# Holding the GLA sample-phase TensorE instructions behind chosen products of a later projection group

A Trainium2 kernel in Tile, reviewed for correctness before it was run.

## The reference

~~~python
import jax, jax.numpy as jnp
from jax import lax
import numpy as np
D_MODEL = 2048
BATCH = 1
SEQ = 256
DEPTH = 2
DEC_BATCH = 8
DEC_SEQ = 8
PAST_LEN = 2048
PAGE_SIZE = 128
N_AB_LAYERS = (DEPTH + 1) // 2
N_LRU_LAYERS = DEPTH // 2
CONV_W = 4
H_A = 8
DK_A = 128
DV_A = 128
H_B = 4
DK_B = 128
DV_B = 256
GLA_LOWRANK = 16
GLA_NORMALIZER = 16.0
W_LRU = D_MODEL
LRU_BLOCKS = 16
LRU_BW = W_LRU // LRU_BLOCKS
LRU_C = 8.0
CHUNK_A = 64
CHUNK_B = 16
KA = H_A * DK_A
VA = H_A * DV_A
KB = H_B * DK_B
VB = H_B * DV_B
AB_IN = 2 * KA + VA + 2 * H_A + VA + 2 * KB + VB + GLA_LOWRANK + VB
AB_OUT = VA + VB
EPS = 1e-6
kernel_name = 'hybrid_gdn_gla_rglru_step'
def _rmsnorm(x, g):
    xf = x.astype(jnp.float32)
    y = xf * lax.rsqrt(jnp.mean(xf * xf, axis=-1, keepdims=True) + EPS)
    return (y * g.astype(jnp.float32)).astype(x.dtype)
def _l2norm(x):
    xf = x.astype(jnp.float32)
    return xf * lax.rsqrt(jnp.sum(xf * xf, axis=-1, keepdims=True) + EPS)
def _causal_conv(x, buf, w, b=None):
    K = w.shape[0]
    T = x.shape[1]
    xp = jnp.concatenate([buf.astype(x.dtype), x], axis=1)
    y = xp[:, 0:T] * w[0]
    for j in range(1, K):
        y = y + xp[:, j:j + T] * w[j]
    if b is not None:
        y = y + b
    return y, xp[:, T:]
def _to_chunks(a, C):
    B, T = a.shape[0], a.shape[1]
    N = -(-T // C)
    a = jnp.pad(a, [(0, 0), (0, N * C - T)] + [(0, 0)] * (a.ndim - 2))
    a = a.reshape((B, N, C) + a.shape[2:])
    return jnp.transpose(a, (1, 0, 3, 2) + tuple(range(4, a.ndim)))
def _from_chunks(o, T):
    N, B, H, C, D = o.shape
    return jnp.transpose(o, (1, 0, 3, 2, 4)).reshape(B, N * C, H, D)[:, :T]
def _gated_delta_rule(q, k, v, g, beta, S0):
    T = q.shape[1]
    DV = v.shape[-1]
    C = min(CHUNK_A, T)
    q, k, v, g, beta = [_to_chunks(a.astype(jnp.float32), C) for a in (q, k, v, g, beta)]
    G = jnp.cumsum(g, axis=-1)
    incl = jnp.tril(jnp.ones((C, C), bool))
    strict = jnp.tril(jnp.ones((C, C), bool), -1)
    diff = G[..., :, None] - G[..., None, :]
    decay = jnp.where(incl, jnp.exp(jnp.where(incl, diff, 0.0)), 0.0)
    kb = k * beta[..., None]
    A = jnp.where(strict, jnp.einsum('nbhid,nbhjd->nbhij', kb, k) * decay, 0.0)
    rhs = jnp.concatenate([v * beta[..., None], kb * jnp.exp(G)[..., None]], axis=-1)
    sol = lax.linalg.triangular_solve(A + jnp.eye(C, dtype=jnp.float32), rhs,
                                      left_side=True, lower=True, unit_diagonal=True)
    u, w = sol[..., :DV], sol[..., DV:]
    qk = jnp.einsum('nbhid,nbhjd->nbhij', q, k) * decay
    qg = q * jnp.exp(G)[..., None]
    def step(S, inp):
        qg_c, k_c, u_c, w_c, G_c, qk_c = inp
        v_new = u_c - jnp.einsum('bhck,bhkv->bhcv', w_c, S)
        o = jnp.einsum('bhck,bhkv->bhcv', qg_c, S) + jnp.einsum('bhij,bhjv->bhiv', qk_c, v_new)
        g_last = G_c[..., -1]
        k_dec = k_c * jnp.exp(g_last[..., None] - G_c)[..., None]
        S = S * jnp.exp(g_last)[..., None, None] + jnp.einsum('bhck,bhcv->bhkv', k_dec, v_new)
        return S, o
    S, o = lax.scan(step, S0.astype(jnp.float32), (qg, k, u, w, G, qk))
    return _from_chunks(o, T), S
def _gla(q, k, v, gk, S0):
    T = q.shape[1]
    C = min(CHUNK_B, T)
    q, k, v, gk = [_to_chunks(a.astype(jnp.float32), C) for a in (q, k, v, gk)]
    Bc = jnp.cumsum(gk, axis=-2)
    incl = jnp.tril(jnp.ones((C, C), bool))
    qg = q * jnp.exp(Bc)
    A = jnp.where(incl, jnp.einsum('nbhik,nbhjk->nbhij', qg, k * jnp.exp(-Bc)), 0.0)
    intra = jnp.einsum('nbhij,nbhjv->nbhiv', A, v)
    def step(S, inp):
        qg_c, k_c, v_c, B_c, intra_c = inp
        o = jnp.einsum('bhck,bhkv->bhcv', qg_c, S) + intra_c
        b_last = B_c[..., -1, :]
        k_dec = k_c * jnp.exp(b_last[..., None, :] - B_c)
        S = S * jnp.exp(b_last)[..., None] + jnp.einsum('bhck,bhcv->bhkv', k_dec, v_c)
        return S, o
    S, o = lax.scan(step, S0.astype(jnp.float32), (qg, k, v, Bc, intra))
    return _from_chunks(o, T), S
def _ab_split_points():
    sizes = [2 * KA + VA, H_A, H_A, VA, KB, KB, VB, GLA_LOWRANK, VB]
    return [int(s) for s in np.cumsum(sizes)[:-1]]
def _ab_mixer(x, S_a, conv_a, S_b, w_in, conv_w, a_log, dt_bias, norm_a, w_lr, b_lr, norm_b, w_out):
    B, T, _ = x.shape
    f32 = jnp.float32
    proj = jnp.einsum('btd,de->bte', x, w_in)
    qkv, b_raw, a_raw, z_a, q_b, k_b, v_b, lr_b, z_b = jnp.split(proj, _ab_split_points(), axis=-1)
    qkv, new_conv_a = _causal_conv(qkv, conv_a, conv_w)
    qkv = jax.nn.silu(qkv)
    q_a, k_a, v_a = jnp.split(qkv, [KA, 2 * KA], axis=-1)
    q_a = _l2norm(q_a.reshape(B, T, H_A, DK_A)) * (DK_A ** -0.5)
    k_a = _l2norm(k_a.reshape(B, T, H_A, DK_A))
    v_a = v_a.reshape(B, T, H_A, DV_A)
    beta = jax.nn.sigmoid(b_raw.astype(f32))
    g = -jnp.exp(a_log.astype(f32)) * jax.nn.softplus(a_raw.astype(f32) + dt_bias.astype(f32))
    o_a, S_a_new = _gated_delta_rule(q_a, k_a, v_a, g, beta, S_a)
    o_a = _rmsnorm(o_a.astype(x.dtype), norm_a) * jax.nn.silu(z_a.reshape(B, T, H_A, DV_A))
    q_b = q_b.reshape(B, T, H_B, DK_B) * (DK_B ** -0.5)
    k_b = k_b.reshape(B, T, H_B, DK_B)
    v_b = v_b.reshape(B, T, H_B, DV_B)
    gk = jax.nn.log_sigmoid((jnp.einsum('btr,rk->btk', lr_b, w_lr) + b_lr).astype(f32)) / GLA_NORMALIZER
    o_b, S_b_new = _gla(q_b, k_b, v_b, gk.reshape(B, T, H_B, DK_B), S_b)
    o_b = _rmsnorm(o_b.astype(x.dtype), norm_b) * jax.nn.silu(z_b.reshape(B, T, H_B, DV_B))
    o = jnp.concatenate([o_a.reshape(B, T, VA), o_b.reshape(B, T, VB)], axis=-1)
    return jnp.einsum('bte,ed->btd', o, w_out), S_a_new, new_conv_a, S_b_new
def _lru_mixer(x, h0, conv_buf, w_in, conv_w, conv_b, w_a, b_a, w_x, b_x, lam, w_out, reset_first):
    B, T, _ = x.shape
    f32 = jnp.float32
    xb, gate = jnp.split(jnp.einsum('btd,de->bte', x, w_in), 2, axis=-1)
    xc, new_buf = _causal_conv(xb, conv_buf, conv_w, conv_b)
    xh = xc.reshape(B, T, LRU_BLOCKS, LRU_BW)
    r = jax.nn.sigmoid((jnp.einsum('btnc,ncd->btnd', xh, w_a).reshape(B, T, W_LRU) + b_a).astype(f32))
    i = jax.nn.sigmoid((jnp.einsum('btnc,ncd->btnd', xh, w_x).reshape(B, T, W_LRU) + b_x).astype(f32))
    log_a = -LRU_C * r * jax.nn.softplus(-lam.astype(f32))
    a = jnp.exp(log_a)
    mult = jnp.sqrt(-jnp.expm1(2.0 * log_a))
    if reset_first:
        mult = mult.at[:, 0].set(1.0)
    bx = mult * i * xc.astype(f32)
    def step(h, inp):
        a_t, b_t = inp
        h = a_t * h + b_t
        return h, h
    hT, hs = lax.scan(step, h0.astype(f32), (jnp.swapaxes(a, 0, 1), jnp.swapaxes(bx, 0, 1)))
    y = jnp.swapaxes(hs, 0, 1).astype(x.dtype) * jax.nn.silu(gate)
    return jnp.einsum('btw,wd->btd', y, w_out), hT, new_buf
def _trunk(x, st_delta, st_dconv, st_gla, st_lru, st_lconv, ab_norm, ab_w_in, ab_conv_w, ab_a_log,
           ab_dt_bias, ab_norm_a, ab_gla_w_lr, ab_gla_b_lr, ab_norm_b, ab_w_out, lru_norm, lru_w_in,
           lru_conv_w, lru_conv_b, lru_w_a, lru_b_a, lru_w_x, lru_b_x, lru_lambda, lru_w_out,
           final_norm, reset_first):
    n_delta, n_dconv, n_gla, n_lru, n_lconv = [], [], [], [], []
    for l in range(DEPTH):
        j = l // 2
        if l % 2 == 0:
            h = _rmsnorm(x, ab_norm[j])
            y, sa, ca, sb = _ab_mixer(h, st_delta[j], st_dconv[j], st_gla[j], ab_w_in[j], ab_conv_w[j],
                                      ab_a_log[j], ab_dt_bias[j], ab_norm_a[j], ab_gla_w_lr[j],
                                      ab_gla_b_lr[j], ab_norm_b[j], ab_w_out[j])
            n_delta.append(sa)
            n_dconv.append(ca)
            n_gla.append(sb)
        else:
            h = _rmsnorm(x, lru_norm[j])
            y, hl, cl = _lru_mixer(h, st_lru[j], st_lconv[j], lru_w_in[j], lru_conv_w[j], lru_conv_b[j],
                                   lru_w_a[j], lru_b_a[j], lru_w_x[j], lru_b_x[j], lru_lambda[j],
                                   lru_w_out[j], reset_first)
            n_lru.append(hl)
            n_lconv.append(cl)
        x = x + y
    return (_rmsnorm(x, final_norm), jnp.stack(n_delta), jnp.stack(n_dconv), jnp.stack(n_gla),
            jnp.stack(n_lru), jnp.stack(n_lconv))
def setup_inputs(seed: int = 0) -> dict:
    key = jax.random.key(seed)
    ks = iter(jax.random.split(key, 32))
    f32 = jnp.float32
    def nrm(shape, scale):
        return jax.random.normal(next(ks), shape, f32) * scale
    NA, NL = N_AB_LAYERS, N_LRU_LAYERS
    out_scale = 0.5
    x_prompt = nrm((BATCH, SEQ, D_MODEL), 1.0)
    x_sample = nrm((DEC_BATCH, DEC_SEQ, D_MODEL), 1.0)
    state_delta = nrm((NA, DEC_BATCH, H_A, DK_A, DV_A), DK_A ** -0.5)
    state_delta_conv = nrm((NA, DEC_BATCH, CONV_W - 1, 2 * KA + VA), 1.0)
    state_gla = nrm((NA, DEC_BATCH, H_B, DK_B, DV_B), 0.1)
    state_lru = nrm((NL, DEC_BATCH, W_LRU), 0.5)
    state_lru_conv = nrm((NL, DEC_BATCH, CONV_W - 1, W_LRU), 1.0)
    ab_norm = 1.0 + nrm((NA, D_MODEL), 0.02)
    ab_w_in = nrm((NA, D_MODEL, AB_IN), D_MODEL ** -0.5)
    ab_conv_w = nrm((NA, CONV_W, 2 * KA + VA), CONV_W ** -0.5)
    ab_a_log = jnp.log(jax.random.uniform(next(ks), (NA, H_A), f32, 1.0, 16.0))
    dt = jnp.exp(jax.random.uniform(next(ks), (NA, H_A), f32, float(np.log(1e-3)), float(np.log(1e-1))))
    ab_dt_bias = dt + jnp.log(-jnp.expm1(-dt))
    ab_norm_a = 1.0 + nrm((NA, DV_A), 0.02)
    ab_gla_w_lr = nrm((NA, GLA_LOWRANK, KB), GLA_LOWRANK ** -0.5)
    ab_gla_b_lr = nrm((NA, KB), 0.01)
    ab_norm_b = 1.0 + nrm((NA, DV_B), 0.02)
    ab_w_out = nrm((NA, AB_OUT, D_MODEL), AB_OUT ** -0.5 * out_scale)
    lru_norm = 1.0 + nrm((NL, D_MODEL), 0.02)
    lru_w_in = nrm((NL, D_MODEL, 2 * W_LRU), D_MODEL ** -0.5)
    lru_conv_w = nrm((NL, CONV_W, W_LRU), CONV_W ** -0.5)
    lru_conv_b = nrm((NL, W_LRU), 0.01)
    lru_w_a = nrm((NL, LRU_BLOCKS, LRU_BW, LRU_BW), LRU_BW ** -0.5)
    lru_b_a = nrm((NL, W_LRU), 0.01)
    lru_w_x = nrm((NL, LRU_BLOCKS, LRU_BW, LRU_BW), LRU_BW ** -0.5)
    lru_b_x = nrm((NL, W_LRU), 0.01)
    u = jax.random.uniform(next(ks), (NL, W_LRU), f32, 0.9, 0.999)
    s = u ** (1.0 / LRU_C)
    lru_lambda = jnp.log(s) - jnp.log1p(-s)
    lru_w_out = nrm((NL, W_LRU, D_MODEL), W_LRU ** -0.5 * out_scale)
    final_norm = 1.0 + nrm((D_MODEL,), 0.02)
    return {'x_prompt': x_prompt, 'x_sample': x_sample,
            'state_delta': state_delta, 'state_delta_conv': state_delta_conv, 'state_gla': state_gla,
            'state_lru': state_lru, 'state_lru_conv': state_lru_conv,
            'ab_norm': ab_norm, 'ab_w_in': ab_w_in, 'ab_conv_w': ab_conv_w, 'ab_a_log': ab_a_log,
            'ab_dt_bias': ab_dt_bias, 'ab_norm_a': ab_norm_a, 'ab_gla_w_lr': ab_gla_w_lr,
            'ab_gla_b_lr': ab_gla_b_lr, 'ab_norm_b': ab_norm_b, 'ab_w_out': ab_w_out,
            'lru_norm': lru_norm, 'lru_w_in': lru_w_in, 'lru_conv_w': lru_conv_w, 'lru_conv_b': lru_conv_b,
            'lru_w_a': lru_w_a, 'lru_b_a': lru_b_a, 'lru_w_x': lru_w_x, 'lru_b_x': lru_b_x,
            'lru_lambda': lru_lambda, 'lru_w_out': lru_w_out, 'final_norm': final_norm}
def reference(x_prompt, x_sample, state_delta, state_delta_conv, state_gla, state_lru, state_lru_conv,
              ab_norm, ab_w_in, ab_conv_w, ab_a_log, ab_dt_bias, ab_norm_a, ab_gla_w_lr, ab_gla_b_lr,
              ab_norm_b, ab_w_out, lru_norm, lru_w_in, lru_conv_w, lru_conv_b, lru_w_a, lru_b_a,
              lru_w_x, lru_b_x, lru_lambda, lru_w_out, final_norm):
    weights = (ab_norm, ab_w_in, ab_conv_w, ab_a_log, ab_dt_bias, ab_norm_a, ab_gla_w_lr, ab_gla_b_lr,
               ab_norm_b, ab_w_out, lru_norm, lru_w_in, lru_conv_w, lru_conv_b, lru_w_a, lru_b_a,
               lru_w_x, lru_b_x, lru_lambda, lru_w_out, final_norm)
    Bp = x_prompt.shape[0]
    f32 = jnp.float32
    z_delta = jnp.zeros((N_AB_LAYERS, Bp, H_A, DK_A, DV_A), f32)
    z_dconv = jnp.zeros((N_AB_LAYERS, Bp, CONV_W - 1, 2 * KA + VA), x_prompt.dtype)
    z_gla = jnp.zeros((N_AB_LAYERS, Bp, H_B, DK_B, DV_B), f32)
    z_lru = jnp.zeros((N_LRU_LAYERS, Bp, W_LRU), f32)
    z_lconv = jnp.zeros((N_LRU_LAYERS, Bp, CONV_W - 1, W_LRU), x_prompt.dtype)
    y_prompt, p_delta, p_dconv, p_gla, p_lru, p_lconv = _trunk(
        x_prompt, z_delta, z_dconv, z_gla, z_lru, z_lconv, *weights, True)
    y_sample, s_delta, s_dconv, s_gla, s_lru, s_lconv = _trunk(
        x_sample, state_delta, state_delta_conv, state_gla, state_lru, state_lru_conv, *weights, False)
    return (y_prompt, y_sample, p_delta, p_dconv, p_gla, p_lru, p_lconv,
            s_delta, s_dconv, s_gla, s_lru, s_lconv)
_drawn_inputs = setup_inputs
def setup_inputs(seed=0):
    import zlib
    import numpy as np
    out = dict(_drawn_inputs(seed))
    spreads = {}
    factors = {'ab_norm_a': 27.199,
     'ab_gla_b_lr': 8.0,
     'ab_norm_b': 31.427,
     'lru_norm': 2.743,
     'lru_b_a': 37.626,
     'lru_b_x': 24.082,
     'final_norm': 7.971,
     'lru_conv_b': 3.117}
    for name, (base, spread) in spreads.items():
        noise = np.random.default_rng([zlib.crc32(name.encode()), seed]).standard_normal(out[name].shape)
        drawn = base * np.exp(spread * noise) if base else spread * noise
        out[name] = __import__('jax').numpy.asarray(drawn.astype(out[name].dtype))
    for name, factor in factors.items():
        out[name] = (out[name] * factor).astype(out[name].dtype)
    return out
~~~

## The kernel before

This version passed the check below.

Parts that the change does not touch are left out, as marked.

~~~python
from contextlib import ExitStack
import concourse.bass as bass
import concourse.tile as tile
from concourse import mybir
from concourse._compat import with_exitstack
F32 = mybir.dt.float32
F32R = mybir.dt.float32r
U32 = mybir.dt.uint32
AF = mybir.ActivationFunctionType
OP = mybir.AluOpType
PSUM = bass.MemoryType.PSUM
P = 128
D = 2048
KT = D // P
TP = 256
TS = 64
NT = TP + TS
NB = 8
EPS = 1e-6
HA = 8
HB = 4
C_QKV, C_B, C_A, C_ZA = 0, 3072, 3080, 3088
C_QB, C_KB, C_VB, C_LR, C_ZB = 4112, 4624, 5136, 6160, 6176
XW = 3 + TP + NB * 11
XA = TP + 9 * 11
LAG = 0
ENG = ()
WARM = 7
NEAR = 8
HP = 10
HE = 50
KEPT = 8
NA0 = 2
NA1 = 1
NA2 = 4
NA3 = 0
QS = 128 ** -0.5
HELD = {}
WAITS = {
    "row_rstd.1": 1, "row_rstd.2": 9, "row_rstd.3": 1, "margins.1": 33, "margins.2": 0, "conv_state_out.1": 0,
    "conv_state_out.2": 0, "later_g.1": 7, "evac_conv_a_evac_taps.1": 9, "evac_conv_a_evac_taps.2": 0,
    "small_work.1": 0, "small_work.2": 2, "small_work.3": 24, "quad_a.1": 2, "quad_a.2": 8, "quad_a.3": 0,
    "quad_a.4": 0, "quad_a.5": 0,  "quad_a.7": 9, "invert32.1": 18, "invert32.2": 15,
    "invert32.4": 2, "invert32.5": 8, "invert.1": 1, "invert.2": 2, "invert.3": 0,
    "quad_out.1": 10, "quad_out.2": 5, "quad_out.3": 0, "quad_b.1": 19, "quad_b.2": 4, "quad_b.3": 2,
    "quad_b.4": 1, "quad_b.5": 2, "quad_b.6": 7, "quad_b.7": 2, "quad_b.8": 0, "delta_half.1": 0,
    "delta_sample.1": 8, "delta_sample.2": 0, "delta_sample.6": 8, "delta_sample.7": 4, "delta_sample.8": 1,
    "delta_sample.4": 8, "delta_sample.5": 4, "gla_out.1": 3, "gla_decays.1": 12, "gla_decays.2": 7,
    "gla_decays.3": 5, "gla_decays.4": 1, "gla_decays.5": 3, "gla_decays.6": 3, "gla_decays.7": 6, "gla.1": 0,
    "gla.2": 5, "gla.3": 3, "gla.4": 11, "gla.5": 11, "evac_gate_apply.1": 14, "evac_gate_apply.2": 3, "evac_res_sumsq.1": 0,
    "evac_res_sumsq.2": 31, "evac_res_sumsq.3": 3, "evac_res_sumsq.4": 13, "evac_lru_evac_taps.1": 5, "evac_lru_evac_taps.2": 13,
# ... lines 52 to 66 left out
def hybrid_step(ctx, tc, x_cols, x_rows, w_head, w_dense, w_small, w_lr, w_gate, par_a, par_b, par_c, gains, last_gain,
# ... lines 68 to 71 left out
    bt_d = nc.dram_tensor("bt_scratch", (4, P, P), F32, kind="Internal").ap()
    bd_d = nc.dram_tensor("bd_scratch", (16, 4, 32, 32), F32, kind="Internal").ap()
    xd_d = nc.dram_tensor("xd_scratch", (16, 4, 32, 32), F32, kind="Internal").ap()
    kt_d = nc.dram_tensor("kt_scratch", (4, 32, 4, P), F32, kind="Internal").ap()
    wv_d = nc.dram_tensor("wv_scratch", (4, 32, 4, P), F32, kind="Internal").ap()
    vk_d = nc.dram_tensor("vk_scratch", (2, 32, 4, 3 * P), F32, kind="Internal").ap()
    xt_d = nc.dram_tensor("xt_scratch", (4, P, P), F32, kind="Internal").ap()
    const = ctx.enter_context(tc.tile_pool(name="const", bufs=1))
    wpool = ctx.enter_context(tc.tile_pool(name="wpool", bufs=1))
    xpool = ctx.enter_context(tc.tile_pool(name="xpool", bufs=1))
    opool = ctx.enter_context(tc.tile_pool(name="opool", bufs=1))
    psum = ctx.enter_context(tc.tile_pool(name="psum", bufs=1, space=PSUM))
    def bank(name):
        return psum.tile([P, 512], F32, name=name, tag="bg", bufs=4)
    def bank4(name):
        return psum.tile([P, 4, P], F32, name=name, tag="bg", bufs=4)
# ... lines 88 to 97 left out
    def advance(queue):
# ... lines 99 to 104 left out
        return False
    marks, held = [], {}
    def behind(i):
        tc.add_manual_dep(i.ins, marks[-1].name, mybir.DependencyInfo(
            mybir.DependencyClass.NoSync, mybir.DependencyReason.DATA), reason="issue_after")
    def order(i, j):
        tc.add_manual_dep(i.ins, getattr(j, "ins", j).name, mybir.DependencyInfo(
            mybir.DependencyClass.NoSync, mybir.DependencyReason.DATA), reason="issue_after")
    def slot(n_lo=1):
        traced = nc.cur_bb.bb.instructions
        k0 = len(traced)
        slot0(n_lo)
        if len(marks) > LAG:
            m = marks[-1 - LAG]
            for i in traced[k0:]:
                if i.engine.name in ENG:
                    tc.add_manual_dep(i, m.name, mybir.DependencyInfo(
# ... lines 122 to 131 left out
    ident = const.tile([P, P], F32, name="ident")
    umask = const.tile([P, P], F32, name="umask")
    slmask = const.tile([P, P], F32, name="slmask")
    u8mask = const.tile([P, P], F32, name="u8mask")
    sl8mask = const.tile([P, P], F32, name="sl8mask")
    ones = const.tile([P, P], F32, name="ones")
    u32mask = const.tile([P, P], F32, name="u32mask")
    cm = const.tile([P, 4, P], F32, name="cm")
    rm8 = const.tile([P, 8], F32, name="rm8")
    rm4 = const.tile([P, 4], F32, name="rm4")
    bm16 = const.tile([P, 16], F32, name="bm16")
    seg = const.tile([P, NT], F32, name="seg")
    mhalf = const.tile([P, 16], F32, name="mhalf")
    rr = const.tile([P, 3], F32, name="rr")
    rb0 = const.tile([P, NT], F32, name="rb0")
    rb1 = const.tile([P, NT], F32, name="rb1")
    pa = const.tile([P, 24, 28], F32, name="pa")
    pb = const.tile([P, 16, 43], F32, name="pb")
    pc = const.tile([P, 7], F32, name="pc")
    clam = const.tile([P, 16], F32, name="clam")
    nclam = const.tile([P, 16], F32, name="nclam")
    sm = const.tile([P, NT + P], F32, name="sm")
    em = const.tile([P, 2], F32, name="em")
    nlow = const.tile([P, 2], F32, name="nlow")
    ones_r = const.tile([P, P], F32R, name="ones_r")
    sl_r = const.tile([P, P], F32R, name="sl_r")
    far = const.tile([P, P], F32, name="far")
    far8 = const.tile([P, P], F32, name="far8")
    gth = const.tile([P, 20], F32R, name="gth")
    gtl = const.tile([P, 20], F32R, name="gtl")
    soft = const.tile([P, 36], F32, name="soft")
    gt = soft[:, :20]
    beta = const.tile([P, 20], F32, name="beta")
    es = const.tile([P, 120], F32, name="es")
    gcum = const.tile([P, 20], F32, name="gcum")
    gend = const.tile([P, 16], F32, name="gend")
    ebs = const.tile([P, 4, 8], F32, name="ebs")
    dta = const.tile([P, 2, 8], F32, name="dta")
    xh = [xpool.tile([P, NT], F32R, name=f"xh{k}") for k in range(KT)]
    xl = [xpool.tile([P, NT], F32R, name=f"xl{k}") for k in range(KT)]
    ob = [opool.tile([P, 4, NT], F32, name=f"ob{k}") for k in range(4)]
    groups, chunks = [], []
    def add_group(evac, after=None, before=None):
        g = dict(evac=evac, after=after, before=before)
        chunks.extend((len(groups), kc) for kc in range(8))
        groups.append(g)
    wst, whl = {}, {}
    def load_chunk(i, engs=None):
        if i >= len(chunks):
            return
        n, kc = chunks[i]
        t = wpool.tile([P, 2, 512], F32, name="wst", tag="wst", bufs=3)
# ... lines 184 to 190 left out
    def load_first():
        for i in range(3):
            t = wst[i] = wpool.tile([P, 2, 512], F32, name="wst", tag="wst", bufs=3)
# ... lines 194 to 199 left out
    def split_first():
        h, l = [wpool.tile([P, 512], F32R, name=n, tag=n, bufs=6) for n in ("wh", "wl")]
# ... lines 202 to 207 left out
    def split_chunk(i, a):
        if i >= len(chunks):
            return
        k = 2 * (i - len(chunks) + 8) + a
        if k >= KT - KEPT + 6:
            h, l = [fin["w"].tile([P, 512], F32R, name=f"{n}{k}") for n in ("wh", "wl")]
        else:
            h = wpool.tile([P, 512], F32R, name="wh", tag="wh", bufs=6)
            l = wpool.tile([P, 512], F32R, name="wl", tag="wl", bufs=6)
# ... lines 217 to 220 left out
    def run_last(g):
        accs = [psum.tile([P, 512], F32, name="acc", tag="acc", bufs=4) for _ in range(4)]
        first = slice(0, P)
        n = NT - P
        def parts(k):
            h, l = whl[len(chunks) - 8 + k // 2, k % 2]
            return zip((h, h, l), (xh[k], xl[k], xh[k]), range(3))
        def product(f, k, cols):
            fs = slice(f * P, (f + 1) * P)
            for w, x, j in parts(k):
                mm = pe.matmul(accs[f][:, cols], w[:, fs], x[:, cols], start=(k == 0 and j == 0),
                               stop=(k == KT - 1 and j == 2), skip_group_check=True)
            marks.append(mm.ins)
        for kc in range(8):
            i = pos[0]
# ... lines 236 to 259 left out
        for f in range(4):
            mm = pe.matmul(turned[:, f * P:(f + 1) * P], ob[3][:, f, first], ident, start=(f == 0), stop=False,
                           skip_group_check=True)
            behind(mm)
# ... lines 264 to 267 left out
        def run(c):
            for _ in range(c):
                k = next(late)
                for w, x, j in parts(k):
                    mm = pe.matmul(turned, x[:, first], w, start=False, stop=(k == KT - 1 and j == 2),
                                   skip_group_check=True)
                marks.append(mm.ins)
        sums = fin["w"].tile([P, 2], F32, name="fsums")
        with tc.issue_after(fin["last"].ins):
            act.activation(sums[:, 0:1], ones[:, 0:1], AF.Sqrt)
        run(1)
        ps = psum.tile([P, 2, P], F32, name="fsp", tag="bg", bufs=4)
# ... lines 280 to 288 left out
        for c, a in ((0, 0), (1, TS)):
            behind(pe.transpose(rows[:, a:a + P], rr[:, c:c + 1].to_broadcast([P, P]), ident))
        def scale(m, half, rows, f0=0, f1=4, eng=sp):
            a, b = ((P, NT), (0, P))[half]
# ... lines 293 to 306 left out
        row = psum.tile([P, 512], F32, name="frs", tag="acc", bufs=4)
        pe.transpose(row[:, :P], rr[:, 2:3].to_broadcast([P, P]), ident)
        o = out[3][:, 4 * n:]
        dve.scalar_tensor_tensor(o, turned, rr[:, 2:3], fin["gr"], op0=OP.mult, op1=OP.mult)
# ... lines 311 to 317 left out
    def run_group(g, hook=None, n_lo=1):
        if g["before"]:
            g["before"]()
        accs = [psum.tile([P, 512], F32, name="acc", tag="acc", bufs=4) for _ in range(4)]
        for kc in range(8):
# ... lines 323 to 326 left out
            def product(f, a, parts=(0, 1, 2)):
# ... lines 328 to 331 left out
                for j in parts:
                    mm = pe.matmul(o, (h, h, l)[j][:, fs], (xh, xl, xh)[j][k], start=(k == 0 and j == 0),
                                   stop=(k == KT - 1 and j == 2))
                marks.append(mm.ins)
                for t in HELD.get((chunks[i][0], 8 * kc + 2 * f + a), ()):
                    for x in held[t]:
                        order(x, mm)
            if i == 0:
# ... lines 340 to 371 left out
    def softplus_small(ws, out, x, shape, nm):
        u, s, s2 = [ws.tile(shape, F32, name=nm + n, tag=nm + n) for n in ("u", "s", "s2")]
# ... lines 374 to 386 left out
    def spread_rows(ps, r):
        for c in range(3):
            a = min(c * P, NT - P)
            behind(pe.transpose(ps[:, a:a + P], r[:, c:c + 1].to_broadcast([P, P]), ident))
    def token_sums(ps, sq, start, stop):
        n = sq.shape[1]
# ... lines 393 to 442 left out
    def conv_state_out(ws, slab_, out):
        stc = ws.tile([P, 4, 27], F32, name="stc", tag="stc", bufs=1)
# ... lines 445 to 451 left out
    start_p = tc.tile_pool(name="start", bufs=1, side="right")
    start = start_p.__enter__()
    smw = start.tile([P, KT, 32], F32, name="smw")
# ... lines 455 to 462 left out
    def slab():
        return env["keep"].tile([P, 4, XA], F32, name="slab", tag="slab", bufs=1)
# ... lines 465 to 467 left out
    def evac_conv_a(slot_name, half, part):
        st = {}
        def before():
            st["ft"] = ft = part * 8 + half * 4
            st["m"] = margins(st, pa[:, ft:ft + 4, 4:28])
            if ft or part:
                tails.append(st["m"])
        def late():
            if part < 2 and half:
                until("gd")
            p_ = env["keep"] if part == 0 else env["lay0b"]
            st["t"] = p_.tile([P, 4, TP], F32, name="qkv", tag=("QP", "KP", "VP")[part], bufs=2)
            env[slot_name, half] = st["t"]
        first = not (half or part)
        def evac(f, acc):
# ... lines 483 to 494 left out
            def taps():
# ... lines 496 to 499 left out
                y = ws.tile([P, XW], F32, name="yc", tag="yc", bufs=2)
# ... lines 501 to 513 left out
                yield from wait("evac_conv_a_evac_taps.2")
            hi.append(taps())
        def after():
            tails.append(conv_state_out(env["ws"], st["p"], dconv[:, st["ft"]:st["ft"] + 4, :]))
            if part == 2 and half == 0:
                hi.append(later(lambda: lo.append(delta_half(0))))
            if part == 0 and half == 1:
                hi.append(later(lambda: lo.extend([delta_half(1), delta_sample()])))
        evac.late = late
        return before, evac, after
# ... lines 524 to 532 left out
    def small_work():
# ... lines 534 to 536 left out
        yield from wait("small_work.4")
        lo2.append(gla_decays())
        ws = env["ws"]
        ps = bank4("smt")
        for c in range(3):
            a = c * P if c < 2 else NT
            pe.transpose(ps[:, c, :], sm[:, a:a + P], ident)
        ts_ = ws.tile([P, 3, 32], F32, name="ts_", tag="ts_")
        dve.tensor_reduce(ts_, ps[:, 0:3].rearrange("p c (j r) -> p c r j", j=4), axis=mybir.AxisListType.X, op=OP.add)
# ... lines 546 to 548 left out
        arg = ws.tile([P, 36], F32, name="ar", tag="ar")
        ar = arg[:, :20]
        dt = ws.tile([P, 20], F32, name="dt", tag="dt")
        al = ws.tile([P, 20], F32, name="al", tag="al")
# ... lines 553 to 572 left out
        gm = ws.tile([P, 5, 16], F32, name="gm", tag="gm")
# ... lines 574 to 606 left out
    def quad_sample():
        q = Quad()
        q.U, q.n = 4, 8
        q.id = 16
        def flat(nm):
            return lambda u: env["SMP" + nm][:, u].rearrange("p q e x -> p (q e x)")
        q.k, q.q, q.v = flat("K"), flat("Q"), flat("V")
        q.gc = 16
        q.um, q.far = u8mask, far8
# ... lines 616 to 618 left out
    def quad_a(q, ws, nbuf):
        U = q.U
        t = lambda nm, shape=[P, 4, P], bufs=nbuf, tag=None: ws.tile(shape, F32, name=nm, tag=tag or nm, bufs=bufs)
        ss = t("ss", [P, 8])
        ps = bank4("kt")
        for u in range(U):
            pe.transpose(ps[:, u, :], q.k(u), ident)
        q.ktm = t("ktm")
        act.activation(q.ktm, ps, AF.Copy)
# ... lines 628 to 632 left out
        for u in range(U):
            pe.transpose(ps[:, u, :], q.q(u), ident)
        for u in range(U):
            j = t("junk", [P, P], 1)
# ... lines 637 to 645 left out
        if q.n == 32:
            ug = ws.tile([P, 2, 4, P], F32R, name="ug", tag="ab", bufs=1)
            ug = [ug[:, i] for i in range(2)]
        else:
            ug = [ws.tile([P, 4, P], F32R, name="ug", tag="qm", bufs=2) for _ in range(2)]
# ... lines 651 to 656 left out
        def summed(mask, nm):
# ... lines 658 to 660 left out
            return ps.rearrange("p (u t) -> p u t", u=4)
        dt = t("dtm", tag="pt")
        if q.late:
            ps = summed(ones_r, "gr")
# ... lines 665 to 682 left out
        for u in range(U):
            pe.transpose(ps[:, u, :], q.v(u), ident)
        q.rv = t("rv")
        scaled4(q.rv, ps, q.bk, NA0)
# ... lines 687 to 714 left out
    def invert32(ws, first):
        n, U = 32, 8
        ab = ws.tile([P, n, n], F32, name="ab", tag="ab")
        xi = ws.tile([P, n, 8], F32, name="xi", tag="xi")
        tmp = ws.tile([P, 80], F32, name="tmp", tag="tmpi")
        xt = ws.tile([P, 8, n], F32, name="xt", tag="xt")
# ... lines 721 to 739 left out
    def invert(ws, n_units, n):
        nb = P // n
        parts = nb * n_units
        ab = ws.tile([parts, n, n], F32, name="ab", tag="ab")
        xi = ws.tile([parts, n, n], F32, name="xi", tag="xi")
        xt = ab
        tmp = ws.tile([parts, n * n // 4], F32, name="tmp", tag="tmpi")
# ... lines 747 to 763 left out
    def load_inv(q, ws):
# ... lines 765 to 768 left out
        else:
            q.xt = ws.tile([P, 4, P], F32, name="XT", tag="XT")
# ... lines 771 to 773 left out
    def quad_out(q, ws, po, u0, U, dst, dst_cols):
        so = ws.tile([P, 4], F32, name="so", tag="so", bufs=2)
        for u in range(U):
            j = ws.tile([P, P], F32, name="junk", tag="junk", bufs=1)
# ... lines 778 to 781 left out
        on = ws.tile([P, 4, P], F32, name="on", tag=q.on_tag, bufs=q.nbuf if q.on_tag == "lg" else 1)
# ... lines 783 to 785 left out
        for u in range(U):
            pe.transpose(ps[:, u, :], on[:, u, :], ident)
        scaled(dst(), dst_cols(ps), pc[:, 4:5])
        yield from wait("quad_out.3")
    def quad_front(qs, x, x2, pt, xt, xc):
# ... lines 791 to 794 left out
        def scale(ps, rows, w):
            for c in range(2):
                dve.tensor_copy(pt[c][rows, :, :w], ps[rows, 4 * c:4 * c + 4, :w])
        for b, dst in ((0, x0), (2, x2)):
            dve.transpose(dst[cut(b)], xc[cut(b)])
        yield from wait("quad_b.2")
        bank8 = lambda name: psum.tile([P, 8, 64], F32, name=name, tag="bg", bufs=4)
# ... lines 802 to 811 left out
        for u in range(U):
            p_ = pt[u // 4][:, u % 4, :n]
            for a in (0, 2):
                pe.matmul(ps[cut(a), u, :n], p_, xt[:, u, cut(a + 1)], start=True, stop=True,
# ... lines 816 to 828 left out
        for u in range(U):
            pe.matmul(ps[:64, u, :], pt[u // 4][:, u % 4, :], xt[:, u, hi_], start=True, stop=True,
                      tile_position=(0, 0))
        act.activation(xt[:64, :, hi_], ps[:64], AF.Copy)
        yield from wait("quad_b.9")
    def quad_b(q, ws, half, c):
        t = lambda nm, shape=[P, 4, P], bufs=1: ws.tile(shape, F32, name=nm, tag=nm, bufs=bufs)
        U = 4
        S = env.get(("S", half))
# ... lines 838 to 853 left out
        wv = ws.tile([P, 4, P], F32, name="wv", tag="X", bufs=1)
# ... lines 855 to 864 left out
        if c == 0:
            S = ob[2][:, :, 0:P]
# ... lines 867 to 875 left out
    def delta_half(half):
        with tc.tile_pool(name=f"gdn{half}", bufs=1, side="right", reuse_waits="tile") as ws:
# ... lines 878 to 882 left out
            xc = ws.tile([P, 8, 32], F32, name="xc", tag="X", bufs=1)
            xt = ws.tile([P, 8, P], F32, name="XT", tag="XT")
# ... lines 885 to 888 left out
            z = ws.tile([P, 8, 96], F32, name="xz", tag="ab", bufs=1)
            pool.memset(z, 0.0)
            pt = [ws.tile([P, 4, 64], F32, name="xp", tag=tag) for tag in ("xi", "xt")]
            for p_ in pt:
                pool.memset(p_, 0.0)
            yield from wait("quad_b.1")
            yield from quad_front(qs, z[:, :, :64], z[:, :, 64:], pt, xt, xc)
            yield from quad_b(qs[0], ws, half, 0)
            yield from weave(quad_end(qs[0], ws, half, 0), quad_b(qs[1], ws, half, 1))
            yield from quad_end(qs[1], ws, half, 1)
        env["done"].add(("b", half))
    def delta_sample():
        with tc.tile_pool(name="gdns", bufs=1, side="right", reuse_waits="tile") as ws:
            q = quad_sample()
            t = lambda nm, shape=[P, 4, P], bufs=1: ws.tile(shape, F32, name=nm, tag=nm, bufs=bufs)
            sts = {}
            def load(u):
                st = ws.tile([P, 2, 8, P], F32, name="st", tag="ST", bufs=2)
# ... lines 907 to 927 left out
            for pr in range(2):
# ... lines 929 to 958 left out
                wv = ws.tile([P, 4, P], F32, name="wv", tag="pt", bufs=1)[:, :2]
# ... lines 960 to 965 left out
                so = ws.tile([P, 2, 2], F32, name="so", tag="so", bufs=2)
                for v in range(2):
                    for a in range(2):
                        j = ws.tile([P, P], F32, name="junk", tag="junk", bufs=1)
# ... lines 970 to 977 left out
                on = ws.tile([P, 2, P], F32, name="on", tag="bt", bufs=1)
# ... lines 979 to 985 left out
                for v in (1, 0):
                    q.turned = pe.transpose(ps[:, v, :], on[:, v, :], ident)
                for e in range(2):
                    scaled(ob[pr][:, e:4:2, TP:].rearrange("p u (q x) -> p u q x", x=16),
# ... lines 990 to 998 left out
    def sample_states(first, last):
        ws = env["upd"]
        def fetch(name, src, off, n, w, bufs):
            t = ws.tile([P, n, w], F32, name=name, tag=name, bufs=bufs)
# ... lines 1003 to 1005 left out
        def parts(t, name, n, w, *cols):
            h = ws.tile([P, n, w], F32R, name=name + "h", tag=name + "h", bufs=1)
            o = ws.tile([P, n, w], F32R, name=name + "p", tag=name + "p", bufs=2)
# ... lines 1009 to 1033 left out
        def state_in(j):
            if j >= last:
                return
            if j < 16:
                st = ws.tile([P, 8, P], F32, name="ust", tag="ust", bufs=5)
                behind(sp.dma_start(st.rearrange("p (e b) v -> p e b v", e=2), pair(state_delta, j)))
                raw["s", j] = raw["s", j + 1] = st
            else:
                u, r = divmod(j - 16, 4)
                hb, h = r % 2, 2 * u + r // 2
                st = ws.tile([P, 4, 256], F32, name="ugt", tag="ust", bufs=5)
                behind(sp.dma_start(st, state_gla[h, :, 4 * hb:4 * hb + 4, :]))
                raw["s", j] = st
        def products(n, w, k, v):
            ps = [psum.tile([P, n, w], F32, name="usn", tag="bg", bufs=4) for _ in range(4)]
# ... lines 1049 to 1120 left out
    def evac_plain(tag, slot_name, idx, smp, scale=None):
        st = {}
        def late():
            until(("a", 1) if idx else ("b", 0))
            p_ = env["keep"] if tag == "QP" else env["lay0b"]
            st["t"] = p_.tile([P, 4, TP], F32, name="gp", tag=tag, bufs=2)
# ... lines 1127 to 1139 left out
    def gla_out(ws, po, n, dst, par="", prompt=True):
        so = ws.tile([P, 1], F32, name="gso", tag="gso" + par, bufs=2)
        j = ws.tile([P, 256], F32, name="gjunk", tag="gjunk" + par, bufs=1)
        act.activation(j[:n], po[:n, :256], AF.Square, accum_out=so[:n])
        pool.tensor_scalar(so[:n], so[:n], 1.0 / 256, EPS, op0=OP.mult, op1=OP.add)
        pool.tensor_tensor(so[:n], so[:n], mhalf[:n, :1], OP.pow)
        yield from wait("gla_out.2" if prompt else "gla_out.3")
        on = ws.tile([P, 256], F32, name="gon", tag="gon" + par, bufs=1)
        dve.tensor_scalar(on[:n], po[:n, :256], so[:n], None, op0=OP.mult)
        yield from wait("gla_out.1" if prompt else "gla_out.4")
        ps = bank("got")
        for hf in range(2):
            i = pe.transpose(ps[:, hf * P:hf * P + n], on[:n, hf * P:(hf + 1) * P], ident[:n, :n])
            if not prompt:
                held.setdefault(len(held) if hf == 0 else len(held) - 1, []).append(i)
        for hf in range(2):
            d, s = dst(hf, ps[:, hf * P:hf * P + n])
            dve.tensor_scalar(d, s, pc[:, 5 + hf:6 + hf], None, op0=OP.mult)
        pass
    def gla_decays():
        yield from wait("gla_decays.8")
        gk = env["gk"] = env["lay0b"].tile([P, 4, NT], F32, name="gk")
        r3 = [t.rearrange("p a b -> p (a b)")[:80] for t in env["lr3"]]
        (w3, wr), (x3, xr) = [t[:, :512] for t in r3], [t[:, 512:512 + NT] for t in r3]
        behind(sp.dma_start(w3, w_lr))
        behind(pool.memset(x3, 0.0))
        tl = env["tl"]
        for q in range(4):
# ... lines 1168 to 1195 left out
    def gla_head(h, ws):
        qs16, kns, krs = env["qs16"], env["kns"], env["krs"]
        par = str(h % 2)
        t = lambda nm, shape, bufs=1: ws.tile(shape, F32, name=nm, tag=nm + par, bufs=bufs)
# ... lines 1200 to 1208 left out
        dve.tensor_mul(q16, qh, e[:, :TP])
        dve.tensor_mul(qs16[:, h, :], env["SMPQB"][:, h, :], e[:, TP:])
        pool.tensor_copy(ebs[:, h, :], e[:, TP + 7:NT:8])
        e = t("ge", [P, NT], 2)
        act.activation(e, c_, AF.Exp, scale=-inv)
        kn = t("kn", [P, TP])
        dve.tensor_mul(kn, kh, e[:, :TP])
        dve.tensor_mul(kns[:, h, :], env["SMPKB"][:, h, :], e[:, TP:])
        yield from wait("gla.1")
        cp = c_[:, :TP]
# ... lines 1219 to 1232 left out
        dve.tensor_mul(parts(k16, 16)[:, :, 0, :], parts(kh, 16)[:, :, 0, :], half(e, 16))
        dve.tensor_mul(krs[:, h, :], env["SMPKB"][:, h, :], e[:, P:P + TS])
        yield from wait("gla.2")
        qd, kd = {}, {}
# ... lines 1237 to 1265 left out
        S = t("gS", [P, 256])
        for c in range(2):
# ... lines 1268 to 1276 left out
            for k0, q0, r0, c0, n in ((0, 64, 0, 0, 64), (0, 32, 64, 64, 32), (64, 96, 96, 96, 32)):
                act.activation(at[k0:k0 + n, q0:q0 + n], ps[r0:r0 + n, 1, c0:c0 + n], AF.Copy)
            pt = bank4("gvt")
            for hf in range(2):
                vt = 2 * h + hf
                pe.transpose(pt[:, hf, :], env["VB", vt // 4][:, vt % 4, cs], ident)
            pe.transpose(pt[:, 2, :], kd[128][:, cs], ident)
            vk = t("gvk", [P, 3, P])
            act.activation(vk, pt[:, :3], AF.Copy)
            yield from wait("gla.3")
            po = bank("gpo")
# ... lines 1288 to 1295 left out
            else:
                dve.scalar_tensor_tensor(S, S, eb[:, 1:2], ps[:, :256], op0=OP.mult, op1=OP.add)
                act.dma_start(p_gla[h], S)
            yield from gla_out(ws, po, P, lambda hf, ps, h=h, cs=cs: (
                ob[2 + h // 2][:, 2 * (h % 2) + hf, cs], ps))
        env["done"].add(("gp", h))
    def gla():
        qs16, kns, krs = env["qs16"], env["kns"], env["krs"]
        first_p, first = opened("glst", "right")
        def state(pool_, h):
            st = pool_.tile([P, 8, 256], F32, name="st", tag="ST", bufs=1 if pool_ is first else 2)
# ... lines 1307 to 1309 left out
        with tc.tile_pool(name="glap", bufs=1, side="right", reuse_waits="tile") as ws:
            for h in (0, 2):
                yield from weave(gla_head(h, ws), gla_head(h + 1, ws))
        with tc.tile_pool(name="glas", bufs=1, side="right", reuse_waits="tile") as ws:
            t = lambda nm, shape, bufs=1: ws.tile(shape, F32, name=nm, tag=nm, bufs=bufs)
            for su in range(2):
                if su == 0:
                    states += [state(ws, 1), state(ws, 2)]
                else:
                    states.append(state(first, 3))
                sts = [states[2 * su], states[2 * su + 1]]
                hs = slice(2 * su, 2 * su + 2)
                flat = lambda x: x[:, hs, :].rearrange("p h t -> p (h t)")
                ps = bank("gsa")
                pe.matmul(ps[:, :P], flat(kns), flat(qs16), start=True, stop=True)
                at = t("gat", [P, P])
                dve.tensor_mul(at, ps[:, :P], u8mask)
                pt = bank4("gvt")
                for hf in range(2):
                    vv = env["SMPVB"].rearrange("p (h f) t -> p f h t", f=2)[:, hf, hs, :]
                    vs = t("gvs", [P, P], 2)
                    pool.tensor_copy(vs.rearrange("p (h t) -> p h t", h=2), vv)
                    pe.transpose(pt[:, hf, :], vs, ident)
                pe.transpose(pt[:, 2, :], flat(krs), ident)
                vk = t("gvk", [P, 3, P])
                dve.tensor_copy(vk, pt[:, :3])
                vtm = vk[:, 0:2, :].rearrange("p a b -> p (a b)")
                m = t("gqm", [P, 4, P])
                dve.tensor_mul(m, cm, flat(qs16)[:, None, :].to_broadcast([P, 4, P]))
                yield from wait("gla.5" if su else "gla.4")
                po = bank("gpo")
                for w in range(4):
                    for j in (2, 3, 0, 1):
                        js = slice(32 * j, 32 * j + 32)
                        pe.matmul(po[js, :256], m[:, w, js], sts[j // 2][:, 4 * (j % 2) + w, :],
                                  start=(w == 0), stop=False, tile_position=(0, 32 * j))
                pe.matmul(po[:, :256], at, vtm, start=False, stop=True)
                to_rows(vk_d[su], vk.rearrange("p a b -> p (a b)"), 3 * P)
                yield from gla_out(ws, po, P, lambda hf, ps: (
                    ob[2 + su][:, hf:4:2, TP:], ps.rearrange("p (h t) -> p h t", h=2)), prompt=False)
        shut(first_p)
        env["done"].add("gla")
    def evac_gate(idx, dst):
        st = {}
        def late():
# ... lines 1355 to 1366 left out
            st["z"] = (p_.tile([P, 4, TP], F32, name="zp", tag=tag, bufs=2), zs)
# ... lines 1368 to 1380 left out
        def after():
            lo.append(apply())
        evac.late = late
        return None, evac, after
# ... lines 1385 to 1409 left out
    def evac_res(m):
        st = {}
        def before():
            def load():
                st["x0"] = env["ws2"].tile([P, 4, NT], F32, name="x0r", tag="x0r", bufs=1)
                yield from wait("resid.1")
                for f in (0, 2):
                    behind(sp.dma_start(st["x0"][:, f:f + 2], x_cols[m, f:f + 2].rearrange("f p t -> p f t")))
                    yield from wait("fill.2")
            tails.append(load())
        def evac(f, acc):
            if f == 0:
                drain(tails)
            dve.tensor_add(ob[m][:, f, :], acc[:, :NT], st["x0"][:, f, :])
        def sumsq():
            ws = env["ws2"]
            sq = ws.tile([P, 4, NT], F32, name="sq", tag="sq", bufs=1)
            act.activation(sq, ob[m], AF.Square)
            yield from wait("evac_res_sumsq.1")
            if m == 0:
                env["sqa"] = ws.tile([P, NT], F32, name="sqa", tag="sqa", bufs=1)
                dve.tensor_reduce(env["sqa"], sq.rearrange("p f t -> p t f"), axis=mybir.AxisListType.X, op=OP.add)
            else:
                s1 = ws.tile([P, NT], F32, name="sq1", tag="sq1", bufs=1)
# ... lines 1434 to 1442 left out
        def after():
            hi.append(sumsq())
        return before, evac, after
    for m in range(4):
        add(evac_res(m))
    def evac_lru(m):
        st = {}
        def before():
            st["m"] = margins(st, pb[:, 4 * m:4 * m + 4, 18:42])
            tails.append(st["m"])
        def late():
            if m >= 2:
                until(("s", m - 2))
            st["x"] = env["ws2"].tile([P, 4, NT], F32, name="xc", tag="xc", bufs=2)
        def evac(f, acc):
# ... lines 1458 to 1464 left out
            def taps():
                y = ws.tile([P, XW], F32, name="yc", tag="yc", bufs=2)
# ... lines 1467 to 1479 left out
                yield from wait("evac_lru_evac_taps.2")
            hi.append(taps())
        def scan_work():
            ws = env["ws2"]
            xc = st["x"]
            w = ws.tile([P, 2, 4, P], F32, name="wax", tag="wax", bufs=1)
            sp.dma_start(w, w_gate[m])
            yield from wait("scan_work.1")
            wh = ws.tile([P, 2, 4, P], F32R, name="waxh", tag="waxh", bufs=1)
            wl = ws.tile([P, 2, 4, P], F32R, name="waxl", tag="waxl", bufs=1)
            xch = ws.tile([P, 4, NT], F32R, name="xch", tag="th")
            xcl = ws.tile([P, 4, NT], F32R, name="xcl", tag="aa")
# ... lines 1492 to 1501 left out
            rr = ws.tile([P, 4, NT], F32, name="rr", tag="rr")
            ii = ws.tile([P, 4, NT], F32, name="ii", tag="ii")
# ... lines 1504 to 1513 left out
            th = ws.tile([P, 4, NT], F32, name="th", tag="th")
            aa = ws.tile([P, 4, NT], F32, name="aa", tag="aa")
# ... lines 1516 to 1532 left out
            t8 = ws.tile([P, 4, 8], F32, name="t8", tag="t8")
# ... lines 1534 to 1545 left out
            ht = ws.tile([P, 4, 9], F32, name="ht", tag="ht")
# ... lines 1547 to 1549 left out
        def after():
            tails.append(conv_state_out(env["ws2"], st["p"], lconv[:, 4 * m:4 * m + 4, :]))
            hi.append(later(lambda: lo.append(scan_work())))
        evac.late = late
        return before, evac, after
    for m in range(4):
        add(evac_lru(m))
    def evac_gate2(m):
# ... lines 1558 to 1574 left out
        def after():
            lo.append(apply())
        evac.late = late
        return None, evac, after
# ... lines 1579 to 1581 left out
    def evac_fin(m):
# ... lines 1583 to 1614 left out
        def after():
            if m < 3:
                tails.append(work())
            else:
                drain(tails)
# ... lines 1620 to 1623 left out
    gcol = const.tile([P, KT], F32, name="gcol")
    pbk = const.tile([P, 3], F32, name="pbk")
# ... lines 1626 to 1631 left out
    pool.iota(seg, pattern=[[1, NT]], base=0, channel_multiplier=-1, allow_small_or_imprecise_dtypes=True)
    dve.tensor_scalar(ident, seg[:, :P], 0.0, None, op0=OP.is_equal)
    fb = start.tile([P, 3, P], F32, name="fb")
    for i, pat in enumerate(([[1, 16], [0, 8]], [[1, 4], [0, 32]], [[0, 2], [1, 8], [0, 8]])):
# ... lines 1636 to 1638 left out
    row = start.tile([P, 3], mybir.dt.int32, name="row")
    pool.iota(row, pattern=[[0, 3]], base=0, channel_multiplier=1)
    low = start.tile([P, 2], mybir.dt.int32, name="low")
    dve.tensor_copy(low, row[:, 0:2])
    pool.iota(bm16, pattern=[[1, 16]], base=0, channel_multiplier=0, allow_small_or_imprecise_dtypes=True)
    act.activation(start.tile([P, 1], F32, name="table"), mhalf[:, 0:1], AF.Copy)
# ... lines 1645 to 1649 left out
    same = start.tile([P, P], F32, name="same")
# ... lines 1651 to 1687 left out
    def start_work():
        yield from wait("start_work.8")
        yield from masks()
        tails.append(tables())
        yield from wait("start_work.1")
        ss = start.tile([P, 3, 2], F32, name="xss")
        junk = start.tile([P, D // 2], F32, name="xjunk")
        tok = []
        for i in range(8):
            if i < 6:
                t = start.tile([P, D // 2], F32, name="xtok", tag="xtok", bufs=3)
                tok.append(t)
                a = min(i // 2 * P, NT - P)
                behind(sp.dma_start(t, x_rows[a:a + P, i % 2 * (D // 2):(i % 2 + 1) * (D // 2)]))
# ... lines 1702 to 1716 left out
    for k in range(1, 4):
        with tc.issue_after(env["xs"][k - 1].ins):
            x_tile(k)
            split_chunk(k // 2, k % 2)
    hi.append(start_work())
    def hook0(kc, f):
        if f == 0 and kc < 4:
# ... lines 1724 to 1727 left out
    def opened(name, side="left"):
        p_ = tc.tile_pool(name=name, bufs=1, side=side, reuse_waits="tile")
# ... lines 1730 to 1735 left out
    for nm in ("Q", "K", "V"):
        env["SMP" + nm] = ws0.tile([P, 4, 4, 2, 16], F32, name="smp" + nm)
    lay0b_p, lay0b = opened("lay0b")
    env["lay0b"] = lay0b
    env["SMPQB"] = lay0b.tile([P, 4, TS], F32, name="smpqb")
    env["SMPKB"] = lay0b.tile([P, 4, TS], F32, name="smpkb")
    env["SMPVB"] = lay0b.tile([P, 8, TS], F32, name="smpvb")
    for nm in ("qs16", "kns", "krs"):
        env[nm] = lay0b.tile([P, 4, TS], F32, name=nm)
    env["lr3"] = [p_.tile([P, 4, TP], dt, name="lr3", tag=tag, bufs=2)
                  for p_, tag, dt in ((ws0, "QP", F32), (lay0b, "KP", F32R))]
    env["zs"] = [ws0.tile([P, 4, TS], F32, name=f"zs{i}") for i in range(2)]
# ... lines 1748 to 1750 left out
    while "start" not in env["done"]:
        advance(hi)
    lo.append(small_work())
    for _ in range(7):
        run_group(next(gi))
    lo.append(gla())
    run_group(next(gi))
    def early_split(src, flag, g=None):
# ... lines 1759 to 1783 left out
    upd_p, env["upd"] = opened("upd", "right")
    lo.append(sample_states(0, 16))
    for k in range(2):
        one(k)
# ... lines 1788 to 1799 left out
    env["hs"] = [keep.tile([P, 4, NT], F32, name=f"hs{m}") for m in range(4)]
# ... lines 1801 to 1813 left out
    fin["sqa"] = fw.tile([P, NT], F32, name="fsqa")
    fin["w"] = fw
    fin["gr"] = fw.tile([P, 512], F32, name="fgr")
    sp.dma_start(fin["gr"], last_gain)
    fin["sq"] = slab().rearrange("p f w -> p (f w)")[:, :4 * NT].rearrange("p (f t) -> p f t", f=4)
    env["upd"] = fw
    lo.append(sample_states(16, 24))
    for k in range(2):
        one(k)
# ... lines 1823 to 1828 left out
_OUTS = [("y_cols", (4, 128, 4 * NT)), ("p_delta", (8, 128, 128)), ("p_gla", (4, 128, 256)),
         ("s_delta", (8, 128, 8, 128)), ("s_gla", (4, 128, 8, 256)), ("dconv", (128, 24, 27)),
         ("lconv", (128, 16, 27)), ("lru_out", (128, 16, 9))]
def _laid_out(v):
# ... lines 1833 to 1840 left out
    return dict(
# ... lines 1842 to 1846 left out
        w_lr=np.tile(np.pad(v["ab_gla_w_lr"][0], ((0, 16), (0, 0))), (3, 1))[:80],
# ... lines 1848 to 1858 left out
def kernel(**inputs):
# ... lines 1860 to 1866 left out
    for name, a in _laid_out({n: _np.asarray(a) for n, a in inputs.items()}).items():
        a = _np.ascontiguousarray(a)
        arrays[f"in_{name}_dram"] = a
        args.append(nc.dram_tensor(f"in_{name}_dram", a.shape, _mybir.dt.from_np(a.dtype), kind="ExternalInput").ap())
    for name, shape in _OUTS:
        args.append(nc.dram_tensor(f"out_{name}_dram", shape, F32, kind="ExternalOutput").ap())
# ... lines 1873 to 1877 left out
    dconv, lconv, h = rows(o["dconv"]), rows(o["lconv"]), rows(o["lru_out"])
    tokens = lambda a: a.reshape(len(a), 128, 4, -1).transpose(3, 0, 2, 1).reshape(-1, 512 * len(a))
    n, yc = 4 * (NT - P), o["y_cols"]
    y = _np.concatenate([_np.concatenate([tokens(yc[:3, :, n:]), yc[3, :, n:]], 1), tokens(yc[:, :, :n])])
# ... lines 1882 to 1887 left out
~~~

## The change

The sample half of the GLA layer issues short TensorE instructions (a score matmul, value and key transposes, output transposes) whose inputs may not be ready when the tensor queue reaches them. The change collects these instructions in `held` under three keys: outputs of the first head pair, outputs of the second, and the second pair's opening matmul and transposes. It then uses the `HELD` table to order them behind named products of group 14, so that dense matmuls fill the time instead of a stalled queue. No arithmetic changes, only issue order.

~~~diff
--- before.py
+++ after.py
@@ -34,9 +34,9 @@
 NA1 = 1
 NA2 = 4
 NA3 = 0
 QS = 128 ** -0.5
-HELD = {}
+HELD = {(14, 55): (0, 2), (14, 91): (1,)}
 WAITS = {
     "row_rstd.1": 1, "row_rstd.2": 9, "row_rstd.3": 1, "margins.1": 33, "margins.2": 0, "conv_state_out.1": 0,
     "conv_state_out.2": 0, "later_g.1": 7, "evac_conv_a_evac_taps.1": 9, "evac_conv_a_evac_taps.2": 0,
     "small_work.1": 0, "small_work.2": 2, "small_work.3": 24, "quad_a.1": 2, "quad_a.2": 8, "quad_a.3": 0,
@@ -1150,9 +1150,9 @@
         ps = bank("got")
         for hf in range(2):
             i = pe.transpose(ps[:, hf * P:hf * P + n], on[:n, hf * P:(hf + 1) * P], ident[:n, :n])
             if not prompt:
-                held.setdefault(len(held) if hf == 0 else len(held) - 1, []).append(i)
+                held.setdefault(1 if 2 in held else 0, []).append(i)
         for hf in range(2):
             d, s = dst(hf, ps[:, hf * P:hf * P + n])
             dve.tensor_scalar(d, s, pc[:, 5 + hf:6 + hf], None, op0=OP.mult)
         pass
@@ -1320,18 +1320,24 @@
                 sts = [states[2 * su], states[2 * su + 1]]
                 hs = slice(2 * su, 2 * su + 2)
                 flat = lambda x: x[:, hs, :].rearrange("p h t -> p (h t)")
                 ps = bank("gsa")
-                pe.matmul(ps[:, :P], flat(kns), flat(qs16), start=True, stop=True)
+                i = pe.matmul(ps[:, :P], flat(kns), flat(qs16), start=True, stop=True)
+                if su:
+                    held[2] = [i]
                 at = t("gat", [P, P])
                 dve.tensor_mul(at, ps[:, :P], u8mask)
                 pt = bank4("gvt")
                 for hf in range(2):
                     vv = env["SMPVB"].rearrange("p (h f) t -> p f h t", f=2)[:, hf, hs, :]
                     vs = t("gvs", [P, P], 2)
                     pool.tensor_copy(vs.rearrange("p (h t) -> p h t", h=2), vv)
-                    pe.transpose(pt[:, hf, :], vs, ident)
-                pe.transpose(pt[:, 2, :], flat(krs), ident)
+                    i = pe.transpose(pt[:, hf, :], vs, ident)
+                    if su:
+                        held[2].append(i)
+                i = pe.transpose(pt[:, 2, :], flat(krs), ident)
+                if su:
+                    held[2].append(i)
                 vk = t("gvk", [P, 3, P])
                 dve.tensor_copy(vk, pt[:, :3])
                 vtm = vk[:, 0:2, :].rearrange("p a b -> p (a b)")
                 m = t("gqm", [P, 4, P])
~~~

## The check

The check is the build for the chip, then a run in the instruction-level simulator with its race detector on. The run must end, and the outputs must be finite and agree with the reference within bounds. The ways it can end:

A. it passes
B. a data race: two accesses to the same memory (SBUF, PSUM or DRAM) that nothing orders, a PSUM bank conflict among them
C. a semaphore race: a wait that different increments can meet, or an increment or clear that is not ordered with a wait and can change what the wait sees
D. deadlock or hang: instructions wait on each other for ever, whether the build finds the cycle, the simulator stops, or the run times out
E. NaN or inf turns up in an output or on the way
F. wrong values: finite, but they differ from the reference by more than the check allows
G. a read of memory that was never written or still holds another tile's data, or an access out of bounds
H. the build refuses the kernel: no space, an operand or instruction that the hardware rules do not allow, or a check of the builder such as low-precision accumulation
I. the chip stops the program with an error

## The review, before the run

The change adds ordering edges only. It touches no operand, shape, dtype or tile, so the risk lies in whether the edges agree with the dataflow.

**Direction of the edges.** `order(x, mm)` calls `tc.add_manual_dep(i.ins, getattr(j, "ins", j).name, ...)` in the same argument order as `behind(i)`, which places `i` behind `marks[-1]`. So each held `x` must issue after `mm`. `x` was traced before `mm`, because `held[t]` is read when `mm` is emitted. The edge therefore points from earlier traced work to later traced work. That is legal only if `mm` needs nothing from `x`.

**Which group is 14.** `add_group` numbers groups from 0.
- The input projections take 512 columns each: six for qkv, two for z_a, one each for q_b and k_b, two for v_b and two for z_b. That makes 14 groups, 0 to 13.
- Group 14 is then `evac_res(0)`, the first output-projection group. Its moving operand `xh[k]`, `xl[k]` must be the split of `ob`.

**Which product is 55.** The key is `8 * kc + 2 * f + a`, so 55 is kc=6, f=3, a=1, which is k = 2*6+1 = 13. That matmul accumulates into `accs[3]` after k = 0..12 and reads all `NT` columns of `xh[13]`, sample columns included. With 2048 rows split as VA then VB, k=8..11 come from `ob[2]` and k=12..15 from `ob[3]`.

**What the held instructions feed.**
- `held[0]`: the su=0 output transposes. They produce `ob[2][:, hf:4:2, TP:]`, which becomes `xh[8..11]`. Those are products 32 to 47, of which the f=3 ones come before 55 in the same accumulation.
- `held[2]`: the su=1 score matmul and the three transposes. They lead to `at` and `vk`, then `po`, `on`, the output transposes, `ob[3][:, hf:4:2, TP:]` and `xh[12..15]`. `xh[13]` is the operand of product 55 itself.

So held[2] waits for product 55, and product 55 waits for held[2] through `at`, `po`, `on`, `ob[3]`, the gate and the split. held[0] closes a second cycle through `ob[2]`. A permuted K order would not rescue it: 14 of the 16 K tiles are consumed by k=13, so at least six of the eight GLA tiles are needed. More buffers would not help either, since this is a data cycle and not a slot shortage. The Trainium skill's TensorE page says matmuls start and complete in program order, so the queue cannot step around it.

**The other key.** `8 * kc + 2 * f + a` reaches at most 56+6+1 = 63. `(14, 91)` never matches, so `held[1]` gets no edge. Harmless alone, but it suggests the positions count matmuls (three per product, 96 before k=8) rather than products. In that unit 55 and 91 would both fall before the first GLA tile.

**Checked and found safe.**
- Keys: su=0 appends under 0. su=1 sets `held[2]` before `gla_out`, so its outputs go under 1. `prompt=True` calls never append.
- No KeyError is expected at product 55: the data it reads must have been traced by then, so keys 0 and 2 exist.
- `held[2]` has four entries: one matmul, two value transposes and one key transpose. All are on the tensor engine, so a NoSync edge suffices in kind.
- PSUM: `gsa`, `gvt`, `gpo` and `got` still come from tag `bg` with four buffers, apart from `acc`. No new sharing.
- Numerics, layouts and initialisation: unchanged.
- Semaphores: the change adds no explicit increment or wait.

The least trusted place is the entry `(14, 55): (0, 2)`. The remaining doubt is the left-out part of `run_group` and the code that launches group 14, which could in principle keep this key from being reached.

Chances: A 8%, B 1%, C 1%, D 85%, E 0.5%, F 1%, G 0.5%, H 2.5%, I 0.5%.

Forecast: D.

## The result

The version deadlocked.

~~~text
DeadlockException: Deadlock detected!
Tile wh_6654 (needed by I-6656, InstActivation from kernel.py::217) is waiting for a slot of tag 'wh' (without tag= or offset=, a tile's tag is its name) of pool 'wpool' (bufs=6); all of that tag's slots are held by wh_6529, wh_6550, wh_6572, wh_6598, wh_6616, wh_6636.
Tile wst_6728 (needed by I-6729, InstDMACopy from kernel.py::187) is waiting for a slot of tag 'wst' (without tag= or offset=, a tile's tag is its name) of pool 'wpool' (bufs=3); all of that tag's slots are held by wst_6582, wst_6626, wst_6666.
If the tiles on a line above must be live at the same time, raise bufs= for their tag or give some of them another tag.
  line 1879, in kernel: with _tile.TileContext(nc) as tc:
~~~

## The repair

A later version passed the same check. Against the failing version:

~~~diff
--- before.py
+++ after.py
@@ -29,19 +29,19 @@
 NEAR = 8
 HP = 10
 HE = 50
 KEPT = 8
 NA0 = 2
 NA1 = 1
 NA2 = 4
 NA3 = 0
 QS = 128 ** -0.5
-HELD = {(14, 55): (0, 2), (14, 91): (1,)}
+HELD = {(14, 18): (0, 2), (14, 30): (1,)}
 WAITS = {
     "row_rstd.1": 1, "row_rstd.2": 9, "row_rstd.3": 1, "margins.1": 33, "margins.2": 0, "conv_state_out.1": 0,
     "conv_state_out.2": 0, "later_g.1": 7, "evac_conv_a_evac_taps.1": 9, "evac_conv_a_evac_taps.2": 0,
     "small_work.1": 0, "small_work.2": 2, "small_work.3": 24, "quad_a.1": 2, "quad_a.2": 8, "quad_a.3": 0,
     "quad_a.4": 0, "quad_a.5": 0,  "quad_a.7": 9, "invert32.1": 18, "invert32.2": 15,
     "invert32.4": 2, "invert32.5": 8, "invert.1": 1, "invert.2": 2, "invert.3": 0,
     "quad_out.1": 10, "quad_out.2": 5, "quad_out.3": 0, "quad_b.1": 19, "quad_b.2": 4, "quad_b.3": 2,
     "quad_b.4": 1, "quad_b.5": 2, "quad_b.6": 7, "quad_b.7": 2, "quad_b.8": 0, "delta_half.1": 0,
     "delta_sample.1": 8, "delta_sample.2": 0, "delta_sample.6": 8, "delta_sample.7": 4, "delta_sample.8": 1,
~~~

## Why

**What the change adds to the schedule.** The edits in `gla_out` and `gla` only record instructions in `held`. Nothing acts on them until `HELD.get((chunks[i][0], 8 * kc + 2 * f + a), ())` matches a key. With `f` up to 3, `a` up to 1 and `kc` up to 7, the position is at most 63. So `(14, 91)` never matches, and the only new edges come from `(14, 55): (0, 2)`. The version with `HELD = {}` passed, so those edges made the deadlock.

**Code order and direction.** The GLA instructions in `held[0]` and `held[2]` are traced first and product 55 of group 14 later. `order(x, mm)` uses the same argument order as `behind`, so each held instruction, the earlier one in code, must issue after `mm`, the later one.

**Why that closes a cycle.** The 14 projection groups (7168 dense columns of 512) are numbers 0 to 13, so group 14 is the first `evac_res`. Position 55 is kc=6, f=3, a=1, which is k=13. That product reads `xh[13]`, which carries the mixer output held in `ob[3]`. It also accumulates in `accs[3]` after k=8 to 11, which carry `ob[2]`.

- `held[2]` is the su=1 score matmul and the value and key transposes. They lead through `at`, `vk`, `po` and `on` to `ob[3][:, hf:4:2, TP:]`.
- `held[0]` is the su=0 output transposes, which lead to `ob[2][:, hf:4:2, TP:]`.

Product 55 therefore needs both sets by data, and both sets wait for product 55 by the new edges.

**How the message follows.** Neither side can issue, so the group 14 products that need GLA rows never run and never release their weight tiles. In the message the holders `wh_6529` to `wh_6636` are numbered before the waiter `wh_6654`. The holders wait for their reading matmuls, and the waiter is the next split in `split_chunk`. The `wst` line is the next link: staging tiles stay held while splits cannot run, so the load of `wst_6728` waits.

One `wh` tile serves one k. Six slots would cover k=8 to 13, and the seventh tile would be k=14. That fits, but the tile numbers were not counted out to trips.

The slots are the symptom. Raising `bufs=`, as the tool suggests, would leave the data cycle in place (not run).

**The repair.** `(14, 18): (0, 2)` removes the fault. Position 18 is kc=2, f=1, a=0, so k=4. It reads rows from the delta half of the output (`ob[0]` and `ob[1]`, k=0 to 7) and, taken in position order, follows only products with k up to 5 (position 17 is kc=2, f=0, a=1). Nothing it needs comes from the held instructions, so this is a cure.

`(14, 30): (1,)` is not what breaks the cycle, since the key it replaces was dead. It makes the edges for `held[1]` live, at k=6, also below the first GLA position of 32. The old numbers divided by three and rounded down give the new ones. That agrees with positions counted in matmuls, three per product, used where the code counts products. The recording lines in `gla` and `gla_out` stay as they were.

**Not settled.** The lines that split `ob` into `xh` and launch group 14 are left out, so the k-to-`ob` map rests on the reference's contraction and on the repair passing. Whether `held[0]` or `held[2]` alone would also deadlock was not run.

## On a chip

The build stopped, so no program reached a chip. If the same edges were emitted as the tensor queue's order anyway, the queue would be expected to wait for ever for `xh` rows that depend on instructions placed behind the waiting product. This is inferred from the code and from the Trainium skill's TensorE page, which has matmuls start and complete in program order, and was not run.

## The review in hindsight

The review was right in letter and cause. The deciding step was to decode the key: "55 is kc=6, f=3, a=1, which is k = 2*6+1 = 13". It then followed `held[2]` through `at`, `po`, `on` and `ob[3]` back to `xh[13]`, the operand of product 55 itself.

The check that `order` makes the held instruction issue after the later product gave the direction. The bound of 63 showed that `(14, 91)` is dead. The remark that both numbers look like matmul counts agrees with the repair's 18 and 30.

One small gap: it called this "a data cycle and not a slot shortage" without tracing where the build would show it. Products stuck from k=8 on keep `wh` tiles, of which `wpool` has six, and then the three `wst` tiles, so a slot message was to be expected from the printed `bufs=6` and `bufs=3`.

## What to carry to other kernels

When an ordering edge puts earlier traced work behind a later instruction, list everything that instruction needs, including earlier steps of its accumulation, and check that none of it comes from the held work. Decode each table key with the formula that looks it up, in that formula's unit, and check its range: where the lookup has a default, as here, a key out of range is silently ignored, and one that is too late can close a cycle. A slot message from the build can be the far end of a data cycle, so find out why the holders are not released before adding buffers.
